# A change to a kernel

A Trainium2 kernel in raw Bass. Each change is traced through the code before it is run; then its result is given, and at the end why.

## The inputs

From the reference program:

~~~python
D_MODEL = 1024
BATCH = 1
SEQ = 1024
DEPTH = 1
GRID_W = 64
CTX_LEN = 256
RET_HEADS = 4
RET_DV = D_MODEL // (2 * RET_HEADS)
RET_DK = RET_DV // 2
HG_HEADS = 4
HG_DV = D_MODEL // (2 * HG_HEADS)
HG_DK = HG_DV
RET_QK_W = RET_HEADS * RET_DK
RET_V_W = RET_HEADS * RET_DV
HG_K_W = HG_HEADS * HG_DK
HG_V_W = HG_HEADS * HG_DV
PROJ_WIDTHS = (RET_QK_W, RET_QK_W, RET_V_W, RET_V_W, HG_K_W, HG_K_W, HG_K_W, HG_V_W, HG_V_W)
PROJ_W = sum(PROJ_WIDTHS)
CHUNK = 64
ROPE_BASE = 10000.0
EPS = 1e-6
N_EXPERTS = 32
TOP_K = 4
D_FF = D_MODEL
SWIGLU_LIMIT = 7.0
SWIGLU_ALPHA = 1.702
MOE_BLOCK = 128
kernel_name = "hybrid_retention_hgrn2_moe_dit"
_drawn_inputs = setup_inputs
def setup_inputs(seed: int = 0) -> dict:
    key = jax.random.key(seed)
    ks = jax.random.split(key, 20)
    f32 = jnp.float32
    sd = D_MODEL ** -0.5
    nrm = lambda k, s: jax.random.normal(k, s, f32)
    return {
        "x": nrm(ks[0], (BATCH, SEQ, D_MODEL)),
        "c": nrm(ks[1], (BATCH, D_MODEL)),
        "ctx": nrm(ks[2], (BATCH, CTX_LEN, D_MODEL)),
        "c_ctx": nrm(ks[3], (D_MODEL,)),
        "w_ada": nrm(ks[4], (DEPTH, D_MODEL, 6 * D_MODEL)) * sd,
        "b_ada": nrm(ks[5], (DEPTH, 6 * D_MODEL)) * 0.02,
        "norm_mix_w": 1.0 + 0.02 * nrm(ks[6], (DEPTH, D_MODEL)),
        "norm_ffn_w": 1.0 + 0.02 * nrm(ks[7], (DEPTH, D_MODEL)),
        "w_in": nrm(ks[8], (DEPTH, D_MODEL, PROJ_W)) * sd,
        "w_out": nrm(ks[9], (DEPTH, D_MODEL, D_MODEL)) * sd,
        "hg_lb": nrm(ks[10], (DEPTH + 1, 2, HG_K_W)) * 0.5,
        "hg_norm_w": 1.0 + 0.02 * nrm(ks[11], (DEPTH, HG_DV)),
        "router_w": nrm(ks[12], (DEPTH, D_MODEL, N_EXPERTS)) * sd,
        "router_b": nrm(ks[13], (DEPTH, N_EXPERTS)) * 0.01,
        "w1": nrm(ks[14], (DEPTH, N_EXPERTS, D_MODEL, 2 * D_FF)) * sd,
        "b1": nrm(ks[15], (DEPTH, N_EXPERTS, 2 * D_FF)) * 0.02,
        "w2": nrm(ks[16], (DEPTH, N_EXPERTS, D_FF, D_MODEL)) * (D_FF ** -0.5),
        "b2": nrm(ks[17], (DEPTH, N_EXPERTS, D_MODEL)) * 0.02,
        "norm_final_w": 1.0 + 0.02 * nrm(ks[18], (D_MODEL,)),
    }
def setup_inputs(seed=0):
    import zlib
    import numpy as np
    out = dict(_drawn_inputs(seed))
    spreads = {}
    factors = {'hg_lb': 2.714,
     'hg_norm_w': 2.982,
     'router_b': 2.855,
     'b1': 6.587,
     'b2': 8.0,
     'norm_final_w': 2.874}
    for name, (base, spread) in spreads.items():
        noise = np.random.default_rng([zlib.crc32(name.encode()), seed]).standard_normal(out[name].shape)
        drawn = base * np.exp(spread * noise) if base else spread * noise
        out[name] = jnp.asarray(drawn.astype(out[name].dtype))
    for name, factor in factors.items():
        out[name] = (out[name] * factor).astype(out[name].dtype)
    return out
~~~

## The kernel

This version passes the check below. Parts that the changes do not touch are left out, as marked.

~~~python
from contextlib import ExitStack
from itertools import accumulate
import numpy as np
import concourse.bass as bass
from concourse import mybir
F32 = mybir.dt.float32
F32R = mybir.dt.float32r
U32 = mybir.dt.uint32
I32 = mybir.dt.int32
ALU = mybir.AluOpType
ACT = mybir.ActivationFunctionType
AX = mybir.AxisListType
P = 128
D = 1024
KT = D // P
CTX, SEQ = 256, 1024
CT, LT = CTX // P, SEQ // P
NT = CT + LT
N = CTX + SEQ
HEADS = 4
RDK = 64
HALF = RDK // 2
ADA = 6 * D
NE = 32
TOPK = 4
EPS = 1e-6
CAP = 256
LIMIT = 7.0
PARTS = SEQ // CAP
UNITS = NE + TOPK * SEQ // CAP
SLOTS = 4
WSLOT = 2048
PIECES, RING = 12, 4
SBUF_TOP = 229344
LEVELS = [64, 32, 16, 8, 4, 2, 1]
# ... lines 36 to 62 left out
    out["experts"] = np.tile(np.arange(NE, dtype=f)[None], (P, 1))
    place = np.arange(NE * SEQ)
    out["empty_lists"] = np.stack([SEQ + place % CAP, 0 * place], 1).astype(f)
    out["spare_rows"] = np.zeros((CAP, D), f)
    e, part = np.arange(NE)[:, None], CAP * np.arange(PARTS)[None]
# ... lines 68 to 72 left out
    def __init__(self, engine, sem, base=0):
        self.engine, self.sem, self.base, self.n = engine, sem, base, 0
    def did(self, ins):
        self.n += 1
        ins.then_inc(self.sem, 1)
        return self.n
    def wait(self, n=None):
        self.engine.wait_ge(self.sem, self.base + (self.n if n is None else n))
    def link(self, ins):
        self.did(ins)
        self.wait()
# ... lines 84 to 86 left out
    def sb(self, name, shape, dt=F32):
        return self.ctx.enter_context(self.nc.sbuf_tensor(name, shape, dt))
    def sb_twice(self, name, shape):
        at = -(-self.nc.sbuf_base // 32) * 32
        x = self.sb(name, shape)
        return x, self.nc.alloc_sbuf_tensor_at(name + "_r", shape, F32R, offset=at)
    def ps(self, name, shape=(P, 512), dt=F32):
        return self.ctx.enter_context(self.nc.psum_tensor(name, list(shape), dt))
    def sem(self, name):
        self.sems.append(self.sem_ctx.enter_context(self.nc.semaphore(name)))
        return self.sems[-1]
# ... lines 98 to 112 left out
        rows = t.sb("rows", [48, P])
# ... lines 114 to 116 left out
        ms = t.sb("ms", [P, NT])
# ... lines 118 to 122 left out
        part = t.sb("part", [P, 2, 512])
# ... lines 124 to 131 left out
        squared = t.sem("squared")
# ... lines 133 to 146 left out
        zeroed = t.sem("mod_zeroed")
# ... lines 148 to 150 left out
        ident = keep["ident"]
# ... lines 152 to 287 left out
    at = h * P + (O_ZF, O_ZB, O_HQ)[i]
# ... lines 289 to 292 left out
def hgrn2(nc, m, dram, keep):
    with ExitStack() as ctx:
# ... lines 295 to 297 left out
        HN = HT * P
# ... lines 299 to 301 left out
        KH = KT // 2
# ... lines 303 to 306 left out
        slots, slots_r, uT, ulo, uhi, ident = keep["slots"], keep["slots_r"], keep["uT"], keep["uT_r"], keep["uhi"], keep["ident"]
        AN = CTX + HN
        at = lambda name, size, offset, dt=F32R: nc.alloc_sbuf_tensor_at(name, [P, size], dt, offset=offset)
# ... lines 310 to 344 left out
        sq = t.sb("h_sq", [P, P])
        ms = t.sb("h_ms", [P, LT])
# ... lines 347 to 367 left out
        ps = [t.ps(f"h_ps{i}") for i in range(4)]
# ... lines 369 to 375 left out
        S = {x: t.sem("h_" + x) for x in names}
        v_out = [t.sem(f"h_v_out{i}") for i in range(4)]
# ... lines 378 to 499 left out
        def _(pe):
# ... lines 501 to 517 left out
            def turned_products(h, i, chunk, a, z):
# ... lines 519 to 523 left out
                hi, lo = Whi[c % 2], Wlo[c % 2]
# ... lines 525 to 695 left out
        def _(act):
# ... lines 697 to 707 left out
            def high_gates(pair):
                act.wait_ge(gw_in[pair], 16)
                act.activation(g_hi[pair][:], g_raw[pair][:], ACT.Copy).then_inc(S["gw_high"], 1)
# ... lines 711 to 971 left out
        def _(v):
# ... lines 973 to 988 left out
            def low_gates(pair):
                v.wait_ge(S["gw_high"], MADE[pair])
                v.tensor_tensor(g_lo[pair][:], g_raw[pair][:], g_hi[pair][:].bitcast(F32), ALU.subtract).then_inc(S["gw_low"], 1)
# ... lines 992 to 1032 left out
            def level(h, half, l):
                lo, hl = half * HN, LEVELS[l]
# ... lines 1035 to 1047 left out
            def states(h, d):
# ... lines 1049 to 1054 left out
                U = lambda i: ups[3 * d + i // 4][:, (i % 4) * P:(i % 4 + 1) * P]
                x, a = state[d], total[:, d, :]
                s.link(v.tensor_copy(x[:, LT, :], U(d)))
                first, order = (0, range(LT - 1)) if d == 0 else (LT - 1, range(LT - 1, 0, -1))
# ... lines 1059 to 1063 left out
            def pick(h, j):
# ... lines 1065 to 1165 left out
def project_retention(nc, m, dram, keep):
    with ExitStack() as ctx:
        t = Machine(nc, ctx).stage(keep)
        KH = KT // 2
        uhi, ulo, slots, slots_r = keep["uhi"], keep["uT_r"], keep["slots"], keep["slots_r"]
        held = t.sb("p_held", [P, 2 * WSLOT])
        whi = keep["early_hi"] + [t.sb("p_whi2", [P, WSLOT], F32R)]
# ... lines 1173 to 1179 left out
        pb = [t.ps(f"p_pb{i}") for i in range(4)]
        prow = t.ps("p_row")
        names = "w_high w_low done taken zeroed row_set ada_added row_summed row_ready row_out b_in trig_in g_sig turned_part turned".split()
        S = {x: t.sem("p_" + x) for x in names}
# ... lines 1184 to 1274 left out
        def _(v):
# ... lines 1276 to 1305 left out
            def rotate(i):
                a = keep["rqk"][:, CT + i, :].rearrange("p (g f d) -> p g f d", g=2 * HEADS, f=2)
                to = keep["rqk"][:, CT + i, :].rearrange("p (h q f d) -> p q h f d", h=HEADS, q=2, f=2)
                four = turns[i % 2]
# ... lines 1310 to 1329 left out
def retention(nc, m, dram, keep):
    with ExitStack() as ctx:
# ... lines 1332 to 1340 left out
        sq = t.sb("r_sq", [P, P])
        ms = [t.sb(f"r_ms{i}", [P, LT]) for i in range(2)]
# ... lines 1343 to 1346 left out
        ps = t.ps("r_ps")
# ... lines 1348 to 1350 left out
        S = {x: t.sem("r_" + x) for x in names}
        o = keep["ret_o"]
        ident = keep["ident"]
        both = lambda h: rqk[:, CT:, h * P:(h + 1) * P]
# ... lines 1355 to 1491 left out
        def _(v):
            c = Steps(v, S["dve"])
            def states(h):
# ... lines 1495 to 1498 left out
                U = lambda b, i: pu[i // 4][b * RDK:(b + 1) * RDK, (i % 4) * P:(i % 4 + 1) * P]
                X = lambda b, j: s_[b * RDK:(b + 1) * RDK, j, :]
                g0, g1 = dcol[0:RDK, h, 4:5], dcol[RDK:, h, 4:5]
# ... lines 1502 to 1511 left out
            def masked(h, g):
# ... lines 1513 to 1515 left out
                v.tensor_tensor(st[h % 2][:, 4 * g:4 * g + 4, :], ps[:].rearrange("p (i n) -> p i n", i=4), decay[:, h].unsqueeze(1).to_broadcast((P, 4, P)), ALU.mult).then_inc(S["st_ready"], 1)
            def finish(h, g):
# ... lines 1518 to 1521 left out
                for j in range(4 * g, 4 * g + 4):
                    v.scalar_tensor_tensor(o[:, h, j, :], po[g][:, (j % 4) * P:(j % 4 + 1) * P], ms[h % 2][:, j:j + 1], gate[:, j, h * P:(h + 1) * P], ALU.mult, ALU.mult).then_inc(S["o_ready"], 1)
# ... lines 1524 to 1534 left out
# ... lines 1535 to 1541 stand in the diff
        rw = t.sb("o_rw", [P, KT, NE])
        rb = t.sb("o_rb", [P, NE])
        earlier = t.sb("o_earlier", [P, P])
        tokens = t.sb("o_tokens", [P, LT])
        experts = t.sb("o_experts", [P, NE])
        base = t.sb("o_base", [P, NE])
        ones = t.sb("o_ones", [P, P])
# ... lines 1549 to 1555 stand in the diff
        warm = t.sb("o_warm", [P, 1])
        vv = [t.sb(f"o_v{j}", [P, D]) for j in range(2)]
# ... lines 1558 to 1560 left out
        top = t.sb("o_top", [P, LT, 8])
        topi = t.sb("o_topi", [P, LT, 8], U32)
        topf = t.sb("o_topf", [P, LT, TOPK])
# ... lines 1564 to 1571 stand in the diff
        dest = t.sb("o_dest", [P, LT * TOPK])
        desti = t.sb("o_desti", [P, LT * TOPK], U32)
# ... lines 1574 to 1576 left out
        mine = t.sb("o_mine", [NE, PARTS, UNITS])
# ... lines 1578 to 1593 stand in the diff
        block = ctx.enter_context(nc.Block())
        NCONST = 8
        @block.sync
# ... lines 1597 to 1603 stand in the diff
            sp.dma_start(fw[:], dram["norm_ffn_w"].to_broadcast((P, D))).then_inc(S["const_in"], 16)
            for i in range(2):
                load(i)
            sp.dma_start(rw[:], dram["router_w"][0].rearrange("(k p) e -> p k e", p=P)).then_inc(S["rw_in"], 16)
            sp.dma_start(rb[:], dram["router_b"].to_broadcast((P, NE))).then_inc(S["const_in"], 16)
            sp.dma_start(tokens[:], dram["tokens"]).then_inc(S["const_in"], 16)
            sp.dma_start(experts[:], dram["experts"]).then_inc(S["const_in"], 16)
            sp.dma_start(iota[:], dram["unit_ids"]).then_inc(S["const_in"], 16)
# ... lines 1612 to 1636 stand in the diff
                if i == 0:
# ... lines 1638 to 1640 left out
                for n in range(2):
                    for k in range(4):
                        src = keep["ret_o"][:, k, i, :] if n == 0 else keep["hg_o"][:, i, k * P:(k + 1) * P]
                        tt = pe.transpose(tb[n][:, k * P:(k + 1) * P], src, ident[:])
                    tt.then_inc(S["m_turned"], 1)
            def project_out(i):
# ... lines 1647 to 1652 stand in the diff
                        pe.wait_ge(S["mlo_ready"], 2 * i + k // 4 + 1)
                    if i == 0 and k % 2 == 0:
                        pe.wait_ge(S["wlo_made"], k // 2 + 1)
                    for n in range(2):
# ... lines 1657 to 1659 left out
                        pe.matmul(out, mhi[i % 2][:, k, :], wlo[k // 2][:, w], start=False, stop=False)
                        mm = pe.matmul(out, mlo[i % 2][:, k, :], whi[k // 2][:, w], start=False, stop=(k == KT - 1))
                mm.then_inc(S["y_done"], 1)
            def project_last(i):
# ... lines 1664 to 1669 stand in the diff
                            pe.wait_ge(S["mlo_ready"], 2 * i + k // 4 + 1)
                        w = slice(k % 2 * D + n * 512, k % 2 * D + (n + 1) * 512)
                        out = py[i % 2][:, n, :]
                        pe.matmul(out, mhi[i % 2][:, k, :], whi[k // 2][:, w], start=(k == 0), stop=False)
# ... lines 1674 to 1676 left out
            def logits(i):
                pe.wait_ge(S["v_ready"], i + 1)
                pe.wait_ge(S["mlo_ready"], 2 * min(LT, i + 3))
                for n in range(2):
                    for k in range(4):
# ... lines 1682 to 1687 stand in the diff
                    mm = pe.matmul(pl[:, 0:NE], vT[:, k, :], rw[:, k, :], start=(k == 0), stop=(k == KT - 1))
                mm.then_inc(S["logits_done"], 1)
            def places(i):
                pe.wait_ge(S["sel_ready"], i + 1)
# ... lines 1692 to 1697 stand in the diff
            keep_warm(12, 1)
            turn_merged(0)
            for i in range(LT):
# ... lines 1701 to 1708 left out
                if i == 0:
                    pe.wait_ge(S["rw_in"], 16)
                    pe.wait_ge(S["late_in"], 16)
# ... lines 1712 to 1725 stand in the diff
            pe.wait_ge(S["unit_step"], 2)
            pe.matmul(pl[0:1, 0:4 * UNITS], ones[0:NE, 0:1], units[:].rearrange("e a u -> e (a u)"), start=True, stop=True).then_inc(S["counted"], 1)
            pe.wait_ge(S["b1_in"], 16)
# ... lines 1729 to 1734 stand in the diff
                for n in range(2):
                    act.wait_ge(S["m_turned"], 2 * i + n + 1)
                    act.activation(mhi[i % 2][:, 4 * n:4 * n + 4, :], tb[n][:].rearrange("p (k n) -> p k n", k=4), ACT.Copy).then_inc(S["mhi_ready"], 1)
            def root(i):
# ... lines 1739 to 1745 stand in the diff
                act.wait_ge(S["top_ready"], i + 1)
                act.activation(ex[:, i, :], ex[:, i, :], ACT.Exp).then_inc(S["exped"], 1)
            def turned_rows(i):
                for n in range(2):
                    act.wait_ge(S["v_turned"], 2 * i + n + 1)
                    act.wait_ge(S["logits_done"], i)
                    act.activation(vT[:, 4 * n:4 * n + 4, :], tb[n][:].rearrange("p (k n) -> p k n", k=4), ACT.Copy).then_inc(S["vT_ready"], 1)
            act.wait_ge(S["set"], 3)
            for j in range(SLOTS):
                act.wait_ge(keep["w_out_in"][j], 16)
# ... lines 1756 to 1762 stand in the diff
                    high_rows(i + 1)
                if i >= 2:
                    exponents(i - 2)
# ... lines 1766 to 1779 stand in the diff
                act.activation(whi[i][:], raw[i][:], ACT.Copy).then_inc(S["first_high"], 1)
            act.wait_ge(S["first_high"], RING - 1)
        @block.vector
        def _(v):
            c = Steps(v, S["dve"])
            def low_rows(i):
                for n in range(2):
                    v.wait_ge(S["mhi_ready"], 2 * i + n + 1)
# ... lines 1788 to 1809 stand in the diff
                        y.then_inc(S["h_ready"], 1)
            def normed(i):
                r, o = ms[i % 2], vv[i % 2]
                v.wait_ge(S["root_ready"], i + 1)
                c.link(v.reciprocal(r[:], r[:]))
# ... lines 1815 to 1821 stand in the diff
                v.tensor_tensor(lg[:, i, :], pl[:, 0:NE], rb[:], ALU.add).then_inc(S["lg_ready"], 1)
                v.wait_ge(S["lg_ready"], i + 1)
                c.link(v.max(out=top[:, i, :], in_=lg[:, i, :]))
                c.did(v.max_index(out=topi[:, i, :], in_max=top[:, i, :], in_values=lg[:, i, :]))
                v.tensor_tensor(ex[:, i, :], top[:, i, 0:TOPK], top[:, i, 0:1].to_broadcast((P, TOPK)), ALU.subtract).then_inc(S["top_ready"], 1)
# ... lines 1827 to 1834 stand in the diff
            def targets(i):
# ... lines 1836 to 1848 stand in the diff
            v.memset(eps[:], EPS).then_inc(S["set"], 1)
            v.memset(yo[:], 0.0).then_inc(S["zeroed"], 1)
            for j in range(SLOTS):
                v.wait_ge(S["whi_made"], j + 1)
# ... lines 1853 to 1858 stand in the diff
            c.link(v.scalar_tensor_tensor(scale[:], scale[:], 1.0, fw[:], ALU.add, ALU.mult))
# ... lines 1860 to 1885 stand in the diff
            begin, begin_all = iota[:, UNITS + 1:UNITS + 1 + PARTS], iota[:, UNITS + 1 + PARTS:]
            v.wait_ge(S["counted"], 1)
            c.link(v.tensor_copy(cnt[:, 0:1], pl[0:NE, 0:1]))
            c.link(v.tensor_tensor(more[:, 1, :], cnt[:, 0:1].to_broadcast((NE, PARTS)), begin, ALU.subtract))
            c.link(v.tensor_scalar(more[:, 0, :], more[:, 1, :], 0.0, None, ALU.is_gt))
            c.link(v.memset(more[0:1, 0, 0:1], 1.0))
            v.tensor_reduce(n_parts[:], more[:, 0, :], AX.X, ALU.add).then_inc(S["unit_step"], 1)
# ... lines 1893 to 1899 left out
            c.link(v.tensor_reduce(keep["own"][0:NE], mine[:].rearrange("e j u -> e u j"), AX.X, ALU.add))
            c.did(v.tensor_scalar(units[:, 0, :], keep["own"][0:NE], ids, None, ALU.mult))
# ... lines 1902 to 1908 left out
            for at in range(NE, P, NE):
                c.did(v.tensor_copy(keep["own"][at:at + NE], keep["own"][0:NE]))
            v.wait_ge(S["counted"], 3)
            v.tensor_copy(keep["units"][:], pl[0:1, 0:4 * UNITS]).then_inc(S["units_done"], 1)
# ... lines 1913 to 1919 stand in the diff
        @block.gpsimd
        def _(g):
            t.clear_stale(g)
            g.wait_ge(keep["emptied"], 32)
            for n in range(LT * TOPK):
                if n % TOPK == 0:
                    g.wait_ge(S["dest_ready"], n // TOPK + 1)
                    g.wait_ge(S["pairs_ready"], n // TOPK + 1)
                g.indirect_dma_start(dram["lists"], bass.IndirectOffsetOnAxis(ap=desti[:, n:n + 1], axis=0),
                                     pairs[:, n // TOPK, n % TOPK, :], None).then_inc(S["scattered"], 16)
            g.wait_ge(S["scattered"], 16 * TOPK * LT)
            g.dma_start(keep["lists"][:], dram["lists"][0:CAP, :].rearrange("(b p) c -> p b c", p=P)).then_inc(keep["lists_in"], 16)
def resident(nc, keep):
    at = SBUF_TOP
# ... lines 1934 to 1936 left out
        keep[name] = nc.alloc_sbuf_tensor_at(name, [P, tiles, HEADS * P], F32, offset=at)
    for name, shape in (("decay", [P, HEADS, P]), ("dcol", [P, HEADS, 5])):
        at -= -(-4 * shape[1] * shape[2] // 32) * 32
        keep[name] = nc.alloc_sbuf_tensor_at(name, shape, F32, offset=at)
    keep["ret_top"] = at
def shared(nc, keep):
    at = SBUF_TOP
    def top(name, shape, dt=F32):
        nonlocal at
        at -= 4 * int(np.prod(shape[1:]))
        return nc.alloc_sbuf_tensor_at(name, shape, dt, offset=at)
# ... lines 1948 to 1954 stand in the diff
# ... lines 1955 to 1962 left out
def experts(nc, m, dram, keep):
    with ExitStack() as ctx:
        t = Machine(nc, ctx).stage(keep)
        NB = CAP // P
        KH = KT // 2
        more = [t.sb_twice(f"e_slot{i}", [P, WSLOT]) for i in range(SLOTS, PIECES)]
# ... lines 1969 to 1975 stand in the diff
        ahi, alo = t.sb("e_ahi", [P, KT, CAP], F32R), t.sb("e_alo", [P, KT, CAP], F32R)
# ... lines 1977 to 1982 left out
        ms, power = t.sb("e_ms", [P, LT + NB]), t.sb("e_power", [P, LT])
# ... lines 1984 to 1994 left out
        S = {n: t.sem("e_" + n) for n in names}
        total_in = [t.sem(f"e_total_in{i}") for i in range(LT)]
        gath = [t.sem(f"e_gath{i}") for i in range(NB)]
        ident, U, own = keep["ident"], keep["units"], keep["own"]
# ... lines 1999 to 2133 left out
        def _(pe):
# ... lines 2135 to 2147 left out
            with pe.Fori(0, n_units) as u:
                cnt = count_of(pe, u)
                base = u * GROUPS + FIRST
                def body(nb):
# ... lines 2152 to 2156 left out
                    def turn_act(hf):
                        g = ACT_GROUP[nb][hf]
# ... lines 2159 to 2166 stand in the diff
                        out = acc[ACC_OF[i // 2]]
# ... lines 2168 to 2172 left out
                        for k in range(KH):
                            w = slice(k * 512, (k + 1) * 512)
                            kk = i % 2 * KH + k
                            mm = three(out[:, b, :], xhi, xlo, kk, slice(b * P, (b + 1) * P), whi[i % RING][:, w], wlo[i][:, w], kk == KT - 1)
                        return mm
                    def turned_products(i, rows):
                        out = by_column(acc[ACC_OF[i // 2]])
                        for c in range(4):
                            for k in range(KH):
                                w = slice(k * 512 + c * P, k * 512 + (c + 1) * P)
                                kk = i % 2 * KH + k
                                first = rows == "high" and i % 2 == 0 and k == 0 and c % 2 == 0
# ... lines 2185 to 2209 left out
                    def down(i, between=None):
                        pe.wait_ge(S["wlo_made"], u * PIECES + (i + 1))
# ... lines 2212 to 2227 stand in the diff
# ... lines 2228 to 2254 left out
        def _(act):
# ... lines 2256 to 2266 left out
            with act.Fori(0, n_units) as u:
                cnt = count_of(act, u)
                base = u * GROUPS + FIRST
                def body(nb):
                    def part(to, k4, b, g):
# ... lines 2272 to 2307 left out
            for i in range(LT):
                act.wait_ge(total_in[i], 16)
                if i:
                    act.wait_ge(S["squared"], i)
                act.activation(square, total[i], ACT.Square, accum_out=ms[:, i:i + 1]).then_inc(S["squared"], 1)
            for b in range(NB):
                act.wait_ge(S["row_added"], b + 1)
                act.wait_ge(S["squared"], LT + b)
                act.activation(square, xg[b][:], ACT.Square, accum_out=ms[:, LT + b:LT + b + 1]).then_inc(S["squared"], 1)
        @block.vector
        def _(v):
            n_units = units_of(v)
            def rest(i, u):
                v.wait_ge(S["whi_made"], u * PIECES + (i + 1))
                v.tensor_tensor(wlo[i % PIECES][:], raw[i % PIECES][:], whi[i % RING][:].bitcast(F32), ALU.subtract).then_inc(S["wlo_made"], 1)
# ... lines 2323 to 2325 left out
            def low_part(to, hi, k4, b, g, count, step):
                v.wait_ge(S["hi_made"], count)
                at = (slice(None), slice(4 * k4, 4 * k4 + 4), slice(b * P, (b + 1) * P))
# ... lines 2329 to 2335 stand in the diff
            v.memset(power[:], -0.5).then_inc(S["power_set"], 1)
            next_index(16)
            pick(0)
# ... lines 2339 to 2343 left out
            with v.Fori(0, n_units) as u:
# ... lines 2345 to 2349 left out
                v.tensor_copy(gate_mid[:], lists[:, :, 1]).then_inc(S["gates_ready"], 1)
                v.tensor_copy(idx_mid[:], idx_next[:]).then_inc(S["mid_ready"], 1)
                def body(nb):
                    def part(to, hi, k4, b, g):
# ... lines 2354 to 2368 left out
                    def gated(hf):
# ... lines 2370 to 2450 left out
def build(nc, dram, stages=99):
    with ExitStack() as ctx:
        m = Machine(nc, ctx)
        dram["ada_rows"] = nc.dram_tensor("ada_rows", [1, 4 * D], F32, kind="Internal").ap()
        dram["v_rows"] = nc.dram_tensor("v_rows", [SEQ, D], F32, kind="Internal").ap()
        dram["sum"] = nc.dram_tensor("sum", [SEQ + CAP, D], F32, kind="Internal").ap()
# ... lines 2457 to 2461 left out
        keep = dict(
# ... lines 2463 to 2466 left out
            ident=m.sb("ident", [P, P]), const_in=m.sem("const_in"),
# ... lines 2468 to 2480 left out
        keep["own"] = m.sb("own", [P, UNITS])
# ... lines 2482 to 2498 left out
    arrays, dram = {}, {}
# ... lines 2500 to 2508 left out
~~~

## The check

Each version is built for the chip and then run in the instruction-level simulator with its race detector on. The run must end, and the outputs must be finite and agree with the reference within bounds. A version can fail by a data race, a semaphore race, a deadlock, NaN or inf, wrong values, a read of memory that it has not written, or a refusal by the build. The simulator fills memory that was never written with NaN and refuses most reads of bytes that still belong to an earlier tile.

## Change 1, to the kernel above

~~~diff
--- before.py
+++ after.py
@@ -1535,7 +1535,7 @@
 def route(nc, m, dram, keep):
     with ExitStack() as ctx:
         t = Machine(nc, ctx).stage(keep)
-        XS = 4
+        XS = 5
         g1 = t.sb("o_g1", [P, D])
         scale, shift = t.sb("o_scale", [P, D]), t.sb("o_shift", [P, D])
         fw = t.sb("o_fw", [P, D])
@@ -1549,7 +1549,7 @@
         x = [t.sb(f"o_x{j}", [P, D]) for j in range(XS)]
         mhi = [t.sb(f"o_mhi{j}", [P, KT, P], F32R) for j in range(2)]
         mlo = [t.sb(f"o_mlo{j}", [P, KT, P], F32R) for j in range(2)]
-        h_ = [t.sb(f"o_h{j}", [P, D]) for j in range(2)]
+        part = t.sb("o_part", [P, D])
         sq = t.sb("o_sq", [P, D])
         ms = [t.sb(f"o_ms{j}", [P, 1]) for j in range(2)]
         eps = t.sb("o_eps", [P, 1])
@@ -1564,8 +1564,13 @@
         ex = t.sb("o_ex", [P, LT, TOPK])
         den = t.sb("o_den", [P, LT])
         pairs = t.sb("o_pairs", [P, LT, TOPK, 2])
-        hot = t.sb("o_hot", [P, LT, TOPK, NE])
-        pick = t.sb("o_pick", [P, LT, TOPK, NE])
+        hot = [t.sb(f"o_hot{j}", [P, TOPK, NE]) for j in range(2)]
+        pick = t.sb("o_pick", [P, TOPK, NE])
+        gated = t.sb("o_gated", [P, TOPK, NE])
+        gate_of = t.sb("o_gate_of", [P, NE])
+        gates4 = [t.sb(f"o_gates4{j}", [P, 4, NE]) for j in range(2)]
+        gT = [t.sb(f"o_gT{j}", [P, P], F32R) for j in range(2)]
+        b2rows = t.sb("o_b2rows", [P, D], F32R)
         sel = t.sb("o_sel", [P, LT, NE])
         seen = t.sb("o_seen", [P, LT + 1, NE])
         place = t.sb("o_place", [P, LT, NE])
@@ -1578,16 +1583,19 @@
         iota = t.sb("o_iota", [NE, UNITS + 1 + 2 * PARTS])
         tb = [t.ps(f"o_tb{i}") for i in range(2)]
         py = [t.ps(f"o_py{j}", [P, 2, 512]) for j in range(2)]
-        pl, pp = t.ps("o_pl"), t.ps("o_pp")
+        small, pb = t.ps("o_small"), t.ps("o_pb")
+        pl, pp, pg = small[:, 0:2 * P], small[:, 2 * P:], pb[:, 0:P]
         names = """rw_in late_in const_in dve set whi_made wlo_made m_turned mhi_ready mlo_ready y_done h_ready squared root_ready v_ready
         v_turned vT_ready logits_done lg_ready top_ready exped sel_ready placed_done pairs_ready
         dest_ready scattered seen_ready counted unit_step units_done
-        zeroed bias_in bias_high bias_ready first_high b1_in b1_turned""".split()
+        zeroed bias_in bias_high bias_ready first_high b1_in b1_turned
+        b2_in b2_scaled b2_high b2_ready gates_ready gates_turned gates_high gates_low shared_done sum_part sum_ready""".split()
         S = {n: t.sem("o_" + n) for n in names}
-        v_out, sum_out = ([t.sem(f"o_{n}{j}") for j in range(2)] for n in ("v_out", "sum_out"))
+        v_out = [t.sem(f"o_v_out{j}") for j in range(2)]
+        sum_out = [t.sem(f"o_sum_out{j}") for j in range(XS)]
         x_in = [t.sem(f"o_x_in{j}") for j in range(XS)]
         ident = keep["ident"]
-        b1rows = x[0][:, 0:4 * P].rearrange("p (t q) -> p t q", t=4)
+        b1rows = part[:, 0:4 * P].rearrange("p (t q) -> p t q", t=4)
         raw, wlo, whi = keep["slots"], keep["slots_r"], keep["whi"]
         yo, bias = keep["yo"], keep["bias"]
         assert nc.sbuf_base <= keep["top"]
@@ -1597,7 +1605,7 @@
         def _(sp):
             def load(i):
                 if i >= XS:
-                    sp.wait_ge(S["h_ready"], i - XS + 1)
+                    sp.wait_ge(sum_out[i % XS], 16 * (i // XS))
                 sp.dma_start(x[i % XS][:], dram["x"][0][i * P:(i + 1) * P, :]).then_inc(x_in[i % XS], 16)
             for n, dst in enumerate((g1, shift, scale)):
                 sp.dma_start(dst[:], dram["ada_rows"][:, n * D:(n + 1) * D].to_broadcast((P, D))).then_inc(S["const_in"], 16)
@@ -1612,25 +1620,33 @@
             sp.dma_start(earlier[:], dram["earlier"]).then_inc(S["late_in"], 16)
             for i in range(2, XS):
                 load(i)
+            for i in range(4):
+                sp.dma_start(vv[0][i * NE:(i + 1) * NE, :], dram["b2"][0]).then_inc(S["b2_in"], 16)
+            sp.dma_start(vv[1][:], dram["ada_rows"][:, 3 * D:].to_broadcast((P, D))).then_inc(S["b2_in"], 16)
             sp.wait_ge(S["zeroed"], 1)
             for i in range(2):
                 sp.dma_start(yo[i * NE:(i + 1) * NE].rearrange("p b n -> p (b n)"), dram["b1"][0]).then_inc(S["bias_in"], 16)
-                sp.dma_start(yo[(i + 2) * NE:(i + 3) * NE, 0, :], dram["b2"][0]).then_inc(S["bias_in"], 16)
+            def store_sum(i):
+                sp.wait_ge(S["sum_ready"], i + 1)
+                sp.dma_start(dram["sum"][i * P:(i + 1) * P, :], x[i % XS][:]).then_inc(sum_out[i % XS], 16)
             for i in range(LT):
-                sp.wait_ge(S["h_ready"], i + 1)
-                sp.dma_start(dram["sum"][i * P:(i + 1) * P, :], h_[i % 2][:]).then_inc(sum_out[i % 2], 16)
-                if i + XS < LT:
-                    load(i + XS)
-                if i == XS:
-                    sp.dma_start(b1rows, dram["b1"][0].rearrange("e (c p) -> (e c) p", p=P).rearrange("(t r) p -> r t p", r=P)).then_inc(S["b1_in"], 16)
                 sp.wait_ge(S["v_ready"], i + 1)
                 sp.dma_start(dram["v_rows"][i * P:(i + 1) * P, :], vv[i % 2][:]).then_inc(v_out[i % 2], 16)
+                if 2 <= i < LT - 1:
+                    store_sum(i - 2)
+                    if i - 2 + XS < LT:
+                        load(i - 2 + XS)
             sp.wait_ge(S["y_done"], LT + 1)
             for i in range(SLOTS):
                 load_piece(sp, dram, keep, raw[i], i, slice(0, 1))
+            sp.wait_ge(S["h_ready"], LT)
+            sp.dma_start(b1rows, dram["b1"][0].rearrange("e (c p) -> (e c) p", p=P).rearrange("(t r) p -> r t p", r=P)).then_inc(S["b1_in"], 16)
+            for i in range(LT - 3, LT):
+                store_sum(i)
             for j in range(2):
                 sp.wait_ge(v_out[j], 16 * LT // 2)
-                sp.wait_ge(sum_out[j], 16 * LT // 2)
+            for j in range(XS):
+                sp.wait_ge(sum_out[j], 16 * ((LT - j + XS - 1) // XS))
         @block.tensor
         def _(pe):
             def turn_merged(i):
@@ -1647,6 +1663,8 @@
                 if i >= 2:
                     pe.wait_ge(S["h_ready"], i - 1)
                 for k in range(KT):
+                    if k in (2, 6) and i >= 3:
+                        shared_rows(i - 3, k // 4)
                     if k == KT // 2 and i >= 2:
                         places(i - 2)
                     if k % 4 == 0:
@@ -1664,6 +1682,8 @@
                 pe.wait_ge(S["h_ready"], i - 1)
                 for n in range(2):
                     for k in range(KT):
+                        if k == KT // 2:
+                            shared_rows(i - 3, n)
                         if (n, k) == (1, 0):
                             places(i - 2)
                         if n == 0 and k % 4 == 0:
@@ -1682,6 +1702,7 @@
                         tt = pe.transpose(tb[n][:, k * P:(k + 1) * P], vv[i % 2][:, (4 * n + k) * P:(4 * n + k + 1) * P], ident[:])
                     tt.then_inc(S["v_turned"], 1)
                 pe.wait_ge(S["lg_ready"], i)
+                pe.wait_ge(S["dest_ready"], i)
                 for k in range(KT):
                     if k % 4 == 0:
                         pe.wait_ge(S["vT_ready"], 2 * i + k // 4 + 1)
@@ -1692,6 +1713,20 @@
                 pe.wait_ge(S["seen_ready"], i + 1)
                 pe.matmul(pp[:, i * NE:(i + 1) * NE], earlier[:], sel[:, i, :], start=True, stop=False)
                 pe.matmul(pp[:, i * NE:(i + 1) * NE], ones[:], seen[:, i, :], start=False, stop=True).then_inc(S["placed_done"], 1)
+            def turn_gates(i):
+                pe.wait_ge(S["gates_ready"], i + 1)
+                pe.wait_ge(S["sum_ready"], i)
+                pe.transpose(pg, gates4[i % 2][:].rearrange("p g e -> p (g e)"), ident[:]).then_inc(S["gates_turned"], 1)
+            def shared_rows(i, n):
+                if n == 0:
+                    pe.wait_ge(S["gates_low"], 2 * i + 2)
+                    if i == 0:
+                        pe.wait_ge(S["b2_ready"], 1)
+                pe.wait_ge(S["sum_part"], i)
+                pe.wait_ge(S["sum_ready"], i)
+                if n == 1:
+                    pe.wait_ge(S["sum_part"], i + 1)
+                pe.matmul(pb[:], gT[i % 2][:], b2rows[:, n * 512:(n + 1) * 512], start=True, stop=True).then_inc(S["shared_done"], 1)
             def keep_warm(n, bank=LT % 2):
                 for _ in range(n):
                     pe.matmul(py[bank][:, 0, 0:P], ident[:], ident[:], start=True, stop=True)
@@ -1712,14 +1747,18 @@
                     pe.wait_ge(S["set"], 2)
                 if i >= 1:
                     logits(i - 1)
+                if i >= 2:
+                    turn_gates(i - 2)
             pe.wait_ge(S["h_ready"], LT - 1)
             keep_warm(7)
             places(LT - 2)
             keep_warm(8)
             logits(LT - 1)
             places(LT - 1)
+            shared_rows(LT - 3, 0)
             pe.wait_ge(S["seen_ready"], 1 + LT)
             pe.wait_ge(S["lg_ready"], LT)
+            pe.wait_ge(S["dest_ready"], LT)
             pe.matmul(pl[0:NE, 0:1], seen[:, LT, :], ones[:, 0:1], start=True, stop=True).then_inc(S["counted"], 1)
             pe.wait_ge(S["unit_step"], 1)
             pe.matmul(pl[0:NE, 0:1], earlier[0:NE, 0:NE], n_parts[:], start=True, stop=True).then_inc(S["counted"], 1)
@@ -1729,6 +1768,13 @@
             for i in range(4):
                 tt = pe.transpose(tb[0][:, i * P:(i + 1) * P], b1rows[:, i, :], ident[:])
             tt.then_inc(S["b1_turned"], 1)
+            shared_rows(LT - 3, 1)
+            turn_gates(LT - 2)
+            shared_rows(LT - 2, 0)
+            shared_rows(LT - 2, 1)
+            turn_gates(LT - 1)
+            shared_rows(LT - 1, 0)
+            shared_rows(LT - 1, 1)
         @block.scalar
         def _(act):
             def high_rows(i):
@@ -1739,7 +1785,7 @@
                 act.wait_ge(S["h_ready"], i + 1)
                 if i:
                     act.wait_ge(S["squared"], i)
-                act.activation(sq[:], h_[i % 2][:], ACT.Square, accum_out=ms[i % 2][:]).then_inc(S["squared"], 1)
+                act.activation(sq[:], x[i % XS][:], ACT.Square, accum_out=ms[i % 2][:]).then_inc(S["squared"], 1)
                 act.wait_ge(S["squared"], i + 1)
                 act.activation(ms[i % 2][:], ms[i % 2][:], ACT.Sqrt, scale=1.0 / D, bias=eps[:]).then_inc(S["root_ready"], 1)
             def exponents(i):
@@ -1756,7 +1802,15 @@
                 act.activation(whi[j][:], raw[j][:], ACT.Copy).then_inc(S["whi_made"], 1)
                 if j == 0:
                     high_rows(0)
+            act.wait_ge(S["b2_scaled"], 1)
+            act.activation(b2rows[:], vv[0][:], ACT.Copy).then_inc(S["b2_high"], 1)
+            def high_gates(i):
+                act.wait_ge(S["gates_turned"], i + 1)
+                act.wait_ge(S["shared_done"], 2 * max(0, i - 1))
+                act.activation(gT[i % 2][:], pg, ACT.Copy).then_inc(S["gates_high"], 1)
             for i in range(LT):
+                if i >= 3:
+                    high_gates(i - 3)
                 if i:
                     root(i - 1)
                 if i + 1 < LT:
@@ -1766,14 +1820,17 @@
                 if i == LT - 1:
                     act.activation(warm[:], eps[:], ACT.Sqrt)
                 if i == 2:
-                    act.wait_ge(S["bias_in"], 16 * 4)
+                    act.wait_ge(S["bias_in"], 16 * 2)
                     act.activation(bias[:], yo[:].rearrange("p b n -> p (b n)"), ACT.Copy).then_inc(S["bias_high"], 1)
                 if i:
                     turned_rows(i - 1)
+            high_gates(LT - 3)
             root(LT - 1)
             exponents(LT - 2)
             turned_rows(LT - 1)
             exponents(LT - 1)
+            high_gates(LT - 2)
+            high_gates(LT - 1)
             act.wait_ge(S["y_done"], LT + 1)
             for i in range(RING - 1):
                 act.wait_ge(keep["w_in"][i], 16)
@@ -1788,22 +1845,22 @@
                     at = (slice(None), slice(4 * n, 4 * n + 4), slice(None))
                     v.tensor_tensor(mlo[i % 2][at], tb[n][:].rearrange("p (k n) -> p k n", k=4), mhi[i % 2][at].bitcast(F32), ALU.subtract).then_inc(S["mlo_ready"], 1)
             def residual(i):
-                h = h_[i % 2]
+                h = x[i % XS]
                 v.wait_ge(S["y_done"], i + 1)
-                if i >= 2:
-                    v.wait_ge(sum_out[i % 2], 16 * (i // 2))
                 v.wait_ge(x_in[i % XS], 16 * (i // XS + 1))
-                c.link(v.tensor_tensor(h[:], py[i % 2][:].rearrange("p a n -> p (a n)"), g1[:], ALU.mult))
-                v.tensor_tensor(h[:], h[:], x[i % XS][:], ALU.add).then_inc(S["h_ready"], 1)
+                if i:
+                    v.wait_ge(S["h_ready"], i)
+                c.link(v.tensor_tensor(part[:], py[i % 2][:].rearrange("p a n -> p (a n)"), g1[:], ALU.mult))
+                v.tensor_tensor(h[:], part[:], h[:], ALU.add).then_inc(S["h_ready"], 1)
             def residual_last(i):
-                h = h_[i % 2]
-                v.wait_ge(sum_out[i % 2], 16 * (i // 2))
+                h = x[i % XS]
                 v.wait_ge(x_in[i % XS], 16 * (i // XS + 1))
+                v.wait_ge(S["h_ready"], i)
                 for n in range(2):
                     at = slice(n * 512, (n + 1) * 512)
                     v.wait_ge(S["y_done"], i + n + 1)
-                    c.link(v.tensor_tensor(h[:, at], py[i % 2][:, n, :], g1[:, at], ALU.mult))
-                    y = v.tensor_tensor(h[:, at], h[:, at], x[i % XS][:, at], ALU.add)
+                    c.link(v.tensor_tensor(part[:, at], py[i % 2][:, n, :], g1[:, at], ALU.mult))
+                    y = v.tensor_tensor(h[:, at], part[:, at], h[:, at], ALU.add)
                     if n == 0:
                         c.link(y)
                     else:
@@ -1815,7 +1872,9 @@
                 if i >= 2:
                     v.wait_ge(v_out[i % 2], 16 * (i // 2))
                     v.wait_ge(S["v_turned"], 2 * (i - 1))
-                c.link(v.scalar_tensor_tensor(o[:], h_[i % 2][:], r[:], scale[:], ALU.mult, ALU.mult))
+                else:
+                    v.wait_ge(S["b2_ready"], 1)
+                c.link(v.scalar_tensor_tensor(o[:], x[i % XS][:], r[:], scale[:], ALU.mult, ALU.mult))
                 v.tensor_tensor(o[:], o[:], shift[:], ALU.add).then_inc(S["v_ready"], 1)
             def choose(i):
                 v.wait_ge(S["logits_done"], i + 1)
@@ -1827,8 +1886,8 @@
                 c.wait()
                 c.link(v.tensor_copy(topf[:, i, :], topi[:, i, 0:TOPK]))
                 shape = (P, TOPK, NE)
-                c.link(v.tensor_tensor(hot[:, i], experts[:].unsqueeze(1).to_broadcast(shape), topf[:, i, :].unsqueeze(2).to_broadcast(shape), ALU.is_equal))
-                v.tensor_reduce(sel[:, i, :], hot[:, i].rearrange("p k e -> p e k"), AX.X, ALU.add).then_inc(S["sel_ready"], 1)
+                c.link(v.tensor_tensor(hot[i % 2][:], experts[:].unsqueeze(1).to_broadcast(shape), topf[:, i, :].unsqueeze(2).to_broadcast(shape), ALU.is_equal))
+                v.tensor_reduce(sel[:, i, :], hot[i % 2][:].rearrange("p k e -> p e k"), AX.X, ALU.add).then_inc(S["sel_ready"], 1)
                 v.wait_ge(S["sel_ready"], i + 1)
                 v.wait_ge(S["seen_ready"], i + 1)
                 v.tensor_tensor(seen[:, i + 1, :], seen[:, i, :], sel[:, i, :], ALU.add).then_inc(S["seen_ready"], 1)
@@ -1836,13 +1895,31 @@
                 four = slice(i * TOPK, (i + 1) * TOPK)
                 v.wait_ge(S["placed_done"], i + 1)
                 c.link(v.tensor_tensor(place[:, i, :], pp[:, i * NE:(i + 1) * NE], base[:], ALU.add))
-                c.link(v.tensor_tensor(pick[:, i], hot[:, i], place[:, i, :].unsqueeze(1).to_broadcast((P, TOPK, NE)), ALU.mult))
-                c.link(v.tensor_reduce(dest[:, four], pick[:, i], AX.X, ALU.add))
+                c.link(v.tensor_tensor(pick[:], hot[i % 2][:], place[:, i, :].unsqueeze(1).to_broadcast((P, TOPK, NE)), ALU.mult))
+                c.link(v.tensor_reduce(dest[:, four], pick[:], AX.X, ALU.add))
                 v.tensor_copy(desti[:, four], dest[:, four]).then_inc(S["dest_ready"], 1)
                 v.wait_ge(S["exped"], i + 1)
                 c.link(v.tensor_reduce(den[:, i:i + 1], ex[:, i, :], AX.X, ALU.add))
                 c.link(v.reciprocal(den[:, i:i + 1], den[:, i:i + 1]))
                 v.tensor_scalar(pairs[:, i, :, 1], ex[:, i, :], den[:, i:i + 1], None, ALU.mult).then_inc(S["pairs_ready"], 1)
+            def gates_by_expert(i):
+                v.wait_ge(S["pairs_ready"], i + 1)
+                c.link(v.tensor_tensor(gated[:], hot[i % 2][:], pairs[:, i, :, 1].unsqueeze(2).to_broadcast((P, TOPK, NE)), ALU.mult))
+                c.link(v.tensor_reduce(gate_of[:], gated[:].rearrange("p k e -> p e k"), AX.X, ALU.add))
+                if i >= 2:
+                    v.wait_ge(S["gates_turned"], i - 1)
+                v.tensor_copy(gates4[i % 2][:], gate_of[:].unsqueeze(1).to_broadcast((P, 4, NE))).then_inc(S["gates_ready"], 1)
+            def low_gates(i):
+                v.wait_ge(S["gates_high"], i + 1)
+                for at in (NE, 3 * NE):
+                    v.tensor_tensor(gT[i % 2][at:at + NE], pg[at:at + NE], gT[i % 2][at:at + NE].bitcast(F32), ALU.subtract).then_inc(S["gates_low"], 1)
+            def add_shared(i, n):
+                at = slice(n * 512, (n + 1) * 512)
+                v.wait_ge(S["shared_done"], 2 * i + n + 1)
+                if n == 0:
+                    v.wait_ge(S["squared"], i + 1)
+                    v.wait_ge(S["v_ready"], i + 1)
+                v.tensor_tensor(x[i % XS][:, at], pb[:], x[i % XS][:, at], ALU.add).then_inc(S["sum_ready" if n else "sum_part"], 1)
             v.memset(ones[:], 1.0).then_inc(S["set"], 1)
             v.memset(seen[:, 0, :], 0.0).then_inc(S["seen_ready"], 1)
             v.memset(den[:], 0.0).then_inc(S["set"], 1)
@@ -1853,6 +1930,11 @@
                 v.tensor_tensor(wlo[j][:], raw[j][:], whi[j][:].bitcast(F32), ALU.subtract).then_inc(S["wlo_made"], 1)
                 if j == 0:
                     low_rows(0)
+            v.wait_ge(S["b2_in"], 16 * 5)
+            v.tensor_tensor(vv[0][:], vv[0][:], vv[1][:], ALU.mult).then_inc(S["b2_scaled"], 1)
+            v.wait_ge(S["b2_high"], 1)
+            v.wait_ge(S["b2_scaled"], 1)
+            v.tensor_tensor(b2rows[2 * NE:], vv[0][2 * NE:], b2rows[2 * NE:].bitcast(F32), ALU.subtract).then_inc(S["b2_ready"], 1)
             v.wait_ge(S["const_in"], 16 * NCONST)
             c.did(v.tensor_scalar(base[:], experts[:], float(SEQ), None, ALU.mult))
             c.did(v.tensor_copy(pairs[:, :, :, 0], tokens[:].unsqueeze(2).to_broadcast((P, LT, TOPK))))
@@ -1860,26 +1942,32 @@
             for i in range(LT):
                 if i:
                     residual(i - 1)
+                if i >= 3:
+                    low_gates(i - 3)
                 if i >= 2:
                     choose(i - 2)
                 if i + 1 < LT:
                     low_rows(i + 1)
+                if i >= 3:
+                    add_shared(i - 3, 0)
                 if i:
                     normed(i - 1)
                 if i >= 2:
                     targets(i - 2)
+                    gates_by_expert(i - 2)
+                if i >= 3:
+                    add_shared(i - 3, 1)
                 if i == 2:
                     v.wait_ge(S["bias_high"], 1)
-                if i in (2, 3):
-                    rows = slice((2 * i - 3) * NE, (2 * i - 2) * NE)
+                    rows = slice(NE, 2 * NE)
                     v.tensor_tensor(bias[rows], yo[rows].rearrange("p b n -> p (b n)"), bias[rows].bitcast(F32), ALU.subtract).then_inc(S["bias_ready"], 1)
                 if i == 4:
-                    for one_hot in keep["pick"]:
-                        c.did(v.memset(one_hot[:].bitcast(F32), 0.0))
+                    c.did(v.memset(keep["pick"][:].bitcast(F32), 0.0))
             residual_last(LT - 1)
             choose(LT - 2)
             normed(LT - 1)
             targets(LT - 2)
+            low_gates(LT - 3)
             choose(LT - 1)
             targets(LT - 1)
             ids = iota[:, UNITS:UNITS + 1]
@@ -1913,7 +2001,15 @@
             v.wait_ge(S["units_done"], 1)
             v.tensor_scalar(keep["units"][:, 2 * UNITS + 1:2 * UNITS + 2], pl[0:1, 2 * UNITS:2 * UNITS + 1], -1.0, None, ALU.add).then_inc(S["units_done"], 1)
             v.wait_ge(S["units_done"], 2)
-            v.wait_ge(S["bias_ready"], 2)
+            for i in (LT - 2, LT - 1):
+                gates_by_expert(i)
+            for n in range(2):
+                add_shared(LT - 3, n)
+            for i in (LT - 2, LT - 1):
+                low_gates(i)
+                for n in range(2):
+                    add_shared(i, n)
+            v.wait_ge(S["bias_ready"], 1)
             v.wait_ge(S["b1_turned"], 1)
             c.link(v.tensor_copy(keep["b1T"][:], tb[0][:].rearrange("p (e c) -> p c e", c=2 * KT)))
             c.link(v.tensor_scalar(keep["b1T"][:, KT:, :], keep["b1T"][:, KT:, :], 1.0, None, ALU.add))
@@ -1948,7 +2044,7 @@
     keep["whi"] = [top(f"whi{i}", [P, WSLOT], F32R) for i in range(RING)]
     keep["yo"] = top("yo", [P, CAP // P, D])
     keep["bias"] = top("bias", [P, 2 * D], F32R)
-    keep["pick"] = [top(f"pick{i}", [P, P], F32R) for i in (1, 2)]
+    keep["pick"] = top("pick", [P, P], F32R)
     keep["top"] = at
 def load_piece(sp, dram, keep, raw, i, e):
     w = (dram["w1"] if i < 8 else dram["w2"])[0][e, :, :].rearrange("a (k p) n -> p (a k) n", p=P)
@@ -1969,7 +2065,7 @@
         raw = keep["slots"] + [x[0] for x in more]
         wlo = keep["slots_r"] + [x[1] for x in more]
         whi, yo, bias = keep["whi"], keep["yo"], keep["bias"]
-        pick1, pick2 = keep["pick"]
+        pick1 = keep["pick"]
         w_in = keep["w_in"]
         lists, lists_in = keep["lists"], keep["lists_in"]
         xhi, xlo = t.sb("e_xhi", [P, KT, CAP], F32R), t.sb("e_xlo", [P, KT, CAP], F32R)
@@ -2159,8 +2255,8 @@
                         pe.wait_ge(S["act_ready"], u * 2 + (hf + 1))
                         bank_free(g)
                         turn(lin[:, 0, :], 0, g % 2).then_inc(S["turned"], TURN_STEP[nb][g])
-                    def three(out, hi, lo, k, c, wh, wl, last):
-                        pe.matmul(out, hi[:, k, c], wh, start=False, stop=False)
+                    def three(out, hi, lo, k, c, wh, wl, last, first=False):
+                        pe.matmul(out, hi[:, k, c], wh, start=first, stop=False)
                         pe.matmul(out, hi[:, k, c], wl, start=False, stop=False)
                         return pe.matmul(out, lo[:, k, c], wh, start=False, stop=last)
                     def products(i, b):
@@ -2212,16 +2308,14 @@
                         for j in range(2):
                             out = acc[Y_ACC[j]]
                             for b in range(nb):
-                                if i == 8:
-                                    pe.matmul(out[:, b, :], pick2[:], bias[:, j * 512:(j + 1) * 512], start=True, stop=False)
                                 for k in range(2):
                                     w = slice(k * D + j * 512, k * D + (j + 1) * 512)
                                     kk = 2 * (i - 8) + k
-                                    mm = three(out[:, b, :], ahi, alo, kk, slice(b * P, (b + 1) * P), whi[i % RING][:, w], wlo[i][:, w], kk == KT - 1)
+                                    mm = three(out[:, b, :], ahi, alo, kk, slice(b * P, (b + 1) * P), whi[i % RING][:, w], wlo[i][:, w], kk == KT - 1, kk == 0)
                             if j == 0 and between:
                                 between()
                         mm.then_inc(S["piece_done"], 1)
-                    pe.wait_ge(S["pick_ready"], u * 2 + 2)
+                    pe.wait_ge(S["pick_ready"], u + 1)
                     if nb == 2:
                         pe.wait_ge(gath[1], u * 16 + 16)
                         for r in range(2):
@@ -2329,7 +2423,6 @@
                 v.tensor_tensor(to[at], tb[g % 2][:].rearrange("p (k n) -> p k n", k=4), hi[at].bitcast(F32), ALU.subtract).then_inc(S["lo_made"], step)
             def pick(u):
                 v.tensor_copy(pick1[0:2 * NE], own[0:2 * NE, bass.ds(u, 1)].to_broadcast((2 * NE, P))).then_inc(S["pick_ready"], 1)
-                v.tensor_copy(pick2[2 * NE:], own[2 * NE:, bass.ds(u, 1)].to_broadcast((2 * NE, P))).then_inc(S["pick_ready"], 1)
                 v.tensor_copy(bcol[:], keep["b1T"][:, :, bass.ds(expert_of(v, u), 1)].rearrange("p c e -> p (c e)")).then_inc(S["bcol_ready"], 1)
             for x in xg:
                 v.memset(x[:], 0.0).then_inc(S["set"], 1)
~~~

### Trace

1. Hunks in order.
- `XS` 4→5. `h_` is replaced by one `part`, and the residual is summed into `x[i % XS]`.
- `hot` becomes 2 slots and `pick` one. New: `gated`, `gate_of`, `gates4`, `gT` (F32R), `b2rows` (F32R).
- PSUM: `small` holds `pl` (columns 0:256) and `pp` (256:512) in one bank. `pb` holds `pg` (0:128). The count stays 2+4+2 = 8 banks.
- Eleven new semaphores, five `sum_out`; `b1rows` now aliases `part`.
- SP: `load` waits on `sum_out`; five `b2_in` DMAs into `vv[0]`, `vv[1]`; `store_sum`; the `b1rows` load moves.
- PE: `shared_rows`, `turn_gates`, `dest_ready` waits.
- ACT: `b2rows` copy, `high_gates`, `bias_in` 32.
- DVE: `gates_by_expert`, `low_gates`, `add_shared`, b2 scaling, `bias_ready` 1.
- `experts`: `pick2` is gone, `start=first`, `pick_ready` `u + 1`.

2. Can PE and DVE meet in `small`? The Trainium skill (PSUM — Partial Sum Buffer) states that two engines in one bank and quadrant collide even at disjoint columns.
- PE order: trip t runs `places(t-2)` inside `project_out(t)`, then `logits(t-1)`. DVE trip s runs `choose(s-2)`, then `targets(s-2)`.
- `logits(i)` against the `targets(i-1)` read of `pp`: closed by `dest_ready >= i`.
- `logits(i)` against the `choose(i-1)` read of `pl`: closed by `lg_ready >= i`.
- `places(j)` waits `sel_ready >= j+1`, which follows the `choose(j)` read of `pl` and `targets(j-1)` on DVE.
- `choose(j+1)` needs `logits_done j+2`, which PE raises after `places(j)`.
- `targets(j)` waits `placed_done j+1`.
- Tail: the `counted` matmul waits `lg_ready 8` and `dest_ready 8`.
- Bits: a `start=True` clears the bank, but each `places` pair and each 8-matmul logits group is contiguous on PE, so no open group is cut.

3. Bank `pb`, tile i: `turn_gates(i)` → `high_gates(i)` → `low_gates(i)` → `shared_rows(i,0)` → `add_shared(i,0)` → `shared_rows(i,1)` → `add_shared(i,1)`.
- The transpose waits `sum_ready >= i`, so the previous tile's last read is done.
- ACT waits `gates_turned i+1`; DVE waits `gates_high i+1`.
- `shared_rows(i,0)` waits `gates_low 2i+2`, two increments per tile.
- `shared_rows(i,1)` waits `sum_part i+1`; `add_shared` waits `shared_done 2i+n+1`.
- Every user of the bank is chained.

4. Does the main loop form a cycle? Take trip t = 3.
- PE `project_out(3)` at k=2 needs `gates_low 2`.
- DVE trip 3 runs `residual(2)` (`y_done 3`, from PE trip 2), then `low_gates(0)`. That needs `high_gates(0)`, first in ACT trip 3, which needs `turn_gates(0)` at the end of PE trip 2.
- `turn_gates(0)` needs `gates_by_expert(0)` in DVE trip 2. That needs `places(0)` and `exponents(0)`, both in trip 2.
- At k=6 PE needs `add_shared(0,0)`, which follows `low_rows(4)` on DVE, and that needs `turn_merged(4)`.
- The position of `turn_merged(i+1)` lies in lines 1701-1708, which are left out. The printed wait in `logits(i)`, `mlo_ready >= 2*min(LT, i+3)`, already requires `turn_merged(i+2)` before `logits(i)`.
- ACT `high_rows(i+1)` waits on the turn. Whether it precedes k=6 of `project_out` is not printed, so this point stays open.
- `logits(t-1)` waits `dest_ready t-1`, from `targets(t-2)` after `normed(t-1)`. Both depend only on `places(t-2)` and `root(t-1)`, which come earlier.

5. Tail order.
- PE trip 7 ends with `turn_gates(5)`: `gates_ready 6` and `sum_ready 5` come from DVE trip 7.
- ACT `high_gates(5)` needs `shared_done 8`, met in `project_last(7)`. It precedes `root(7)`, and DVE trip 7 needs only `root(6)`.
- `shared_rows(5,0)` needs `low_gates(5)`, which DVE runs after `targets(6)` and before `choose(7)`.
- `shared_rows(5,1)` follows the three `counted` matmuls and the `b1_in` transposes. It needs `add_shared(5,0)`, which DVE runs after `units_done 2`.
- `b1_in` needs SP past `y_done 9` and `h_ready 8`, before `store_sum(5)`. No cycle forms.
- Tiles 6 and 7 then alternate as in step 3. `gates_by_expert(7)` waits `gates_turned 6`, already met.

6. `hot` reuse: `choose(7)` writes `hot[1]` after `gates_by_expert(5)` in trip 7. `gates_by_expert(6)` reads `hot[0]`, which nothing rewrites after `choose(6)`. `gate_of` is rewritten by the reduce of `gates_by_expert(7)` after the unwaited copy of tile 6, with one linked instruction between them. The skill says the DVE queue is strict FIFO, and that instruction's completion was waited on. The same holds for `dest` and `pick`.

7. `x` slots.
- SP loop: i=2 stores tile 0 and loads tile 5 into `x[0]` after `sum_out[0] >= 16`. i=3 loads 6, i=4 loads 7; i=5 and i=6 store tiles 3 and 4; the tail stores 5, 6, 7.
- Final waits: 32, 32, 32, 16, 16, matching tiles {0,5}, {1,6}, {2,7}, {3}, {4}.
- SP i=2: `v_ready 3` and `sum_ready 1` both come in DVE trip 3. `normed(4)` needs the `v_out` store at SP i=2, which is issued first.
- `residual(5)` in trip 6 needs `load(5)`, which depends only on trip 3.
- `add_shared` waits `squared i+1` and `v_ready i+1` before overwriting `x`.
- `part` reuse is guarded by `h_ready i`, and the `b1rows` DMA by `h_ready 8`.

8. b2 staging.
- Four 32-row DMAs fill `vv[0]` and one fills `vv[1]`; the wait is for the full 80.
- ACT copies after `b2_scaled`; DVE rewrites rows 64: after `b2_high`.
- `normed(0)` and `normed(1)` wait `b2_ready`.
- ACT reaches the copy after its four `whi_made`, and DVE raises `b2_scaled` after the same four. No cycle.
- Values: `gT` row blocks are hi, lo, hi, lo and `b2rows` blocks are hi, hi, lo, lo, which gives all four products over K=128.
- Whether `ada_rows[:, 3*D:]` is the gate that scales the expert output, and is written by then, depends on lines left out.

9. Operands.
- `low_gates` takes one PSUM input and one SBUF input at partitions 32 or 96.
- The `b2rows` subtract has both inputs at partition 64.
- The transpose is fp32 128×128; the matmul writes 512 columns, one bank.
- `gT` reuse: `high_gates(i)` waits `shared_done 2(i-1)`, which covers tile i-2.

10. SBUF per partition: `x` +4096, `h_`→`part` −4096, `hot` −3072, `pick` −3584, `gated` +512, `gate_of` +128, `gates4` +1024, `gT` +1024, `b2rows` +4096. The net is +128 bytes, while `top` rises by 512. The assert keeps its margin.

11. `experts`.
- `kk == 0` happens once per (j, b), at i=8, k=0, the same point as the removed `start=True` matmul, which carried no wait.
- `pick` now increments once per unit, matching `u + 1`.
- `bias` rows 64: come from the zeroed `yo` and meet the zero rows of `pick1`.
- Other waiters on `pick_ready` or `bias_ready` may lie in lines left out.

12. No printed line shows a fault. The riskiest new access is the shared bank `small`, closed by `pe.wait_ge(S["dest_ready"], i)` and `pe.wait_ge(S["dest_ready"], LT)`. The open points are the placement of `turn_merged`, whether `ada_rows[:, 3*D:]` is the gate and is written by then, and the unseen `pick_ready` or `bias_ready` waits. The version is expected to pass.

Verdict before the run: it passes the check (chance of passing: 66 in 100).

### Result

The version passed the check. It also gave the right result on a Trainium2 chip.

## Why change 1 passed

A near version failed with a data race:

~~~text
PsumBankConflict: PSUM bank conflict (core 0): PE WRITE(o_small) and the earlier DVE READ(o_small) both use PSUM bank 6, partitions 0-31, and nothing orders them: the earlier instruction is DVE instruction #856 and engine PE is only synchronized with DVE instructions through #855.
Prior Instruction I-8870 : DVE TensorTensor wait:S[o_placed_done]>=1 out=[dt.float32@o_place_set:[[256, 128], [1, 32]]] in=[dt.float32@o_small_set+256:[[512, 128], [1, 32]], dt.float32@o_base_set:[[32, 128], [1, 32]]] op=AluOpType.add  update:S[o_dve]++1
[cut]
~~~

From that version to this one:

~~~diff
--- before.py
+++ after.py
@@ -1703,5 +1703,5 @@
                     tt.then_inc(S["v_turned"], 1)
                 pe.wait_ge(S["lg_ready"], i)
-                pe.wait_ge(S["dest_ready"], i - 1 if i else 0)
+                pe.wait_ge(S["dest_ready"], i)
                 for k in range(KT):
                     if k % 4 == 0:
~~~

The riskiest place is bank `small`. In the kernel before the change `pl` and `pp` were separate tensors, `t.ps("o_pl"), t.ps("o_pp")`, so logits matmuls and `pp` reads could overlap safely. Now they are columns 0:256 and 256:512 of one bank. The rule comes from the Trainium skill (PSUM — Partial Sum Buffer): two engines in one bank and quadrant collide even at disjoint columns. The message applies the same rule.

The line that keeps it right is `pe.wait_ge(S["dest_ready"], i)` in `logits(i)`. `targets(i-1)` reads `pp` in its first instruction and raises `dest_ready` to i three instructions later, so the matmuls into `pl` start after that read.

The near version waits for `i - 1 if i else 0`. I-8870 waits `o_placed_done>=1` and reads `o_small_set+256`, 32 columns, which is the `place` add of `targets(0)`. The PE write is cut from the message; it is likely `logits(1)`, whose wait there is `dest_ready >= 0`. Its `v_ready` wait of 2 covers the end of `normed(1)`, directly before `targets(0)` on DVE, which fits "through #855" against #856. `lg_ready >= 1` covers only the `choose(0)` read. No chip run of the near version is shown (not run).

The trace in hindsight. Step 2 decided it, closing `logits(i)` against `targets(i-1)` with `dest_ready >= i`.

False steps, none changing the outcome:
- Step 4, "depend only on `places(t-2)` and `root(t-1)`": `normed` also waits `v_out` and `v_turned`, or `b2_ready` for tiles 0 and 1.
- Step 5, "needs only `root(6)`": trip 7 also waits `gates_high` 5 and `exped` 6.
- Step 5, "met in `project_last(7)`": `shared_done` reaches 8 with `shared_rows(3, 1)`, which runs in `project_out(6)`, one trip earlier.
- Step 6, "The same holds for `dest` and `pick`": `dest[:, four]` is a separate slice per tile, and the reduce reading `pick` is itself linked.

Steps 4, 8 and 11 rested on left-out lines. The pass settles them: no cycle through `turn_merged`, `ada_rows[:, 3 * D:]` gives the right values, and the `pick_ready` and `bias_ready` counts are met.

To carry over. When two PSUM tensors are merged into column ranges of one bank, list every access to either range, reads included, against every access to the other by another engine. Then run the wait count for the first tiles to confirm that it names the latest reader, not the one before.
